# A change to a kernel

A Trainium2 kernel in raw Bass. Each change is traced through the code before it is run; then its result is given, and at the end why.

## The inputs

From the reference program:

~~~python
D_MODEL = 2048
BATCH = 1
SEQ = 256
DEPTH = 1
N_DIFF_HEADS = 8
DIFF_QK_DIM = 64
DIFF_V_DIM = 2 * DIFF_QK_DIM
N_DSA_HEADS = 8
DSA_HEAD_DIM = 128
N_IDX_HEADS = 16
IDX_DIM = 64
INDEX_TOPK = 256
D_FF = ((8 * D_MODEL // 3 + 255) // 256) * 256
ROPE_THETA = 500000.0
ROPE_FRACTION = 4
Q_BLOCK = 128
ADA_CHUNKS = 6
RMS_EPS = 1e-6
DIFF_Q = N_DIFF_HEADS * 2 * DIFF_QK_DIM
DIFF_K = N_DIFF_HEADS * 2 * DIFF_QK_DIM
DIFF_V = N_DIFF_HEADS * DIFF_V_DIM
DSA_Q = N_DSA_HEADS * DSA_HEAD_DIM
DSA_K = DSA_HEAD_DIM
DSA_V = DSA_HEAD_DIM
IDX_Q = N_IDX_HEADS * IDX_DIM
IDX_K = IDX_DIM
IDX_W = N_IDX_HEADS
PROJ_SIZES = (DIFF_Q, DIFF_K, DIFF_V, DSA_Q, DSA_K, DSA_V, IDX_Q, IDX_K, IDX_W)
PROJ_TOTAL = sum(PROJ_SIZES)
MIX_WIDTH = DIFF_V + N_DSA_HEADS * DSA_HEAD_DIM
GRID_W = 64
N_META = 16
EPS = 1e-6
NEG_INF = -1e30
NA_HEADS = 8
NA_HEAD_DIM = 128
NA_WIN_ROWS = 8
NA_WIN_COLS = 16
NA_COL_BLOCK = 16
NA_KEY_COLS = NA_COL_BLOCK + NA_WIN_COLS
MLA_HEADS = 8
MLA_Q_RANK = 512
def setup_inputs(seed=0):
    out = dict(first_inputs(seed))
    for name, value in second_inputs(seed + 1).items():
        if name != "x":
            out[name + "_2"] = value
    return out
def setup_inputs(seed=0):
    import zlib
    import numpy as np
    out = dict(_drawn_inputs(seed))
    spreads = {}
    factors = {'g_ffn_post': 3.429,
     'lambda_q1': 8.0,
     'na_q_g_2': 3.783,
     'na_k_g_2': 3.006,
     'na_meta_bias_2': 11.905,
     'mla_cq_g_2': 4.405,
     'mla_q_g_2': 4.319,
     'mla_k_g_2': 4.763,
     'conv_b_2': 30.433,
     'na_rpb_2': 5.655,
     'na_out_g_2': 2.758,
     'mla_out_g_2': 2.79,
     'ffn_norm_g_2': 4.083}
    for name, (base, spread) in spreads.items():
        noise = np.random.default_rng([zlib.crc32(name.encode()), seed]).standard_normal(out[name].shape)
        drawn = base * np.exp(spread * noise) if base else spread * noise
        out[name] = __import__('jax').numpy.asarray(drawn.astype(out[name].dtype))
    for name, factor in factors.items():
        out[name] = (out[name] * factor).astype(out[name].dtype)
    return out
~~~

## The kernel

This version passes the check below. Parts that the changes do not touch are left out, as marked.

~~~python
from contextlib import ExitStack
import math
import numpy as np
import concourse.bass as bass
from concourse import mybir
from concourse.alu_op_type import AluOpType as ALU
F32 = mybir.dt.float32
F32R = mybir.dt.float32r
I32 = mybir.dt.int32
ACT = mybir.ActivationFunctionType
AX = mybir.AxisListType.X
P = 128
D = 2048
KT = D // P
S = 256
META = 16
N2 = S + META
NC = S + 2
FF = 5632
FT = FF // P
COLS = 512
UK = 4
# ... lines 23 to 31 left out
TOPK = 64
LAM_INIT = 0.8 - 0.6
EPS = 1e-6
# ... lines 35 to 45 left out
V_GAPOST, V_GFPRE, V_GFPOST, V_MIX, V_FFN, V_CONVB = 128, 144, 160, 176, 192, 208
# ... lines 47 to 79 left out
    first = np.clip(q - 8, 0, 48)
# ... lines 81 to 95 left out
BLOCKS_OUT1 = BLOCKS_IN1 + 4
BLOCKS_IN2 = BLOCKS_OUT1 + 22 + 4 + 8
BLOCKS_UP = BLOCKS_IN2 + 8
BLOCKS_NA = BLOCKS_UP + 4
BLOCKS_OUT2 = BLOCKS_NA + 4
BLOCKS_ALL = BLOCKS_OUT2 + 22 + 4
FREED_IN2 = BLOCKS_IN2 - 11
FREED_UP = BLOCKS_UP - 11
FREED_NA = BLOCKS_NA - 11
# ... lines 105 to 109 left out
ADA_ORDER = [0, 4, 1, 5, 2, 6, 3, 7, *range(8, 24)]
# ... lines 111 to 131 left out
class Count:
    def __init__(self, at=0):
        self.at, self.i, self.per = at, None, 0
    def enter(self, i, per):
        self.i, self.per, self.start = i, per, self.at
    def leave(self, times):
        assert self.at - self.start == self.per, (self.at - self.start, self.per)
        self.at, self.i = self.start + self.per * times, None
    def value(self, more=0, every=1):
        n = (self.at + more) // every
        return n if self.i is None or not self.per else n + self.i * (self.per // every)
# ... lines 143 to 146 left out
        self.eng, self.sem, self.n = eng, sem, Count()
    def __call__(self, *links):
        for ins in links:
# ... lines 150 to 152 left out
def program(nc, a):
    with ExitStack() as ctx:
        def sem(name):
            return ctx.enter_context(nc.semaphore(name))
        cursor = [2208]
        def place(name, shape, dt=F32, at=None):
            size = 4 * int(np.prod(shape[1:]))
            if at is None:
                at, cursor[0] = cursor[0], (cursor[0] + size + 31) // 32 * 32
            return nc.alloc_sbuf_tensor_at(name, shape, dt, offset=at)
# ... lines 163 to 171 left out
        x_res = place("x_res", [P, KT, N2])
        x_hi_at = cursor[0]
        x_hi = place("x_hi", [P, KT, N2], F32R)
        x_lo_at = cursor[0]
        x_lo = place("x_lo", [P, KT, N2], F32R)
        branch_f = place("branch_f", [P, KT, S], at=x_hi_at)
# ... lines 178 to 180 left out
        hid_lo = place("hid_lo", [P, FT, S], F32R)
        arena_end = cursor[0]
# ... lines 183 to 190 stand in the diff
        rstd = place("rstd", [P, 4])
        newton = place("newton", [P, 2, 4])
# ... lines 193 to 211 left out
        (mrow, mrow_t, zq, zr), _ = over(acc_at, ("mrow", [8, N2]), ("mrow_t", [P, 3, 8]), ("zq", [P, 8, 8]),
                                         ("zr", [P, 8, 8]))
# ... lines 214 to 225 left out
        (rope_s, rope_c), _ = over(sheets_at, ("rope_s", [P, 2, 2, S]), ("rope_c", [P, 2, 2, S]))
        xtok = place("xtok", [P, 2, D], at=vtok_at)
        (packs, lam_in, pos_i), _ = over(sheets_at, ("packs", [P, 4, P]), ("lam_in", [P, 4, 64]),
                                         ("pos_i", [P, S], I32))
        staged = [place(f"staged{i}", [P, UK * COLS], at=(x_hi_at if i < 4 else arena) + 8192 * (i % 4))
                  for i in range(8)]
        (branch_a, branch_a_ssq), _ = over(arena, ("branch_a", [P, KT, S]),
                                           ("branch_a_ssq", [P, 2, S]))
        branch_f_ssq = place("branch_f_ssq", [P, 2, S], at=x_lo_at + 4 * D)
        res2_ssq = place("res2_ssq", [P, 2, NC], at=arena)
        (proj2, vtok2, sheets2, turned2, na_out, mla_out), end = over(
            arena, ("proj2", [P, 43, N2]), ("vtok2", [P, 3, 8, P]), ("sheets2", [P, 3, 2, N2]),
            ("turned2", [P, 2, 3 * S]), ("na_out", [P, 8, NC]), ("mla_out", [P, 8, NC]))
        assert end <= arena_end, end - arena_end
        sq_wide = place("sq_wide", [P, 7, N2], at=end - 4 * 8 * NC)
        stat2 = place("stat2", [16, 2, N2], at=end - 4 * 2 * 8 * NC - 4 * 2 * 3 * S)
        na_out_ssq = place("na_out_ssq", [P, 2, NC], at=x_hi_at + 4 * 14 * N2)
        mla_out_ssq = place("mla_out_ssq", [P, 2, NC], at=x_hi_at + 4 * 14 * N2)
# ... lines 244 to 246 left out
        (rope_s2, rope_c2), _ = over(arena + 43 * N2 * 4 + 12288, ("rope_s2", [64, 2, N2]),
                                     ("rope_c2", [64, 2, N2]))
        out_tok = place("out_tok", [P, 2, COLS], at=arena)
        bank = [ctx.enter_context(nc.psum_tensor(f"bank{i}", [P, COLS], F32)) for i in range(8)]
# ... lines 251 to 258 left out
        tile_done = sem("tile_done")
        bank_freed = sem("bank_freed")
# ... lines 261 to 276 left out
        n_presum = sem("norm_presummed")
        n_sq, n_col, n_rstd, n_bc, n_app, n_hi, n_lo = (sem("norm_" + s) for s in (
# ... lines 279 to 285 left out
        h_scored, h_masked, h_exp, h_normed, h_turned, h_copied, h_out, h_taken, h_low = (
            sem("head_" + s) for s in ("scored", "masked", "exp", "normed", "turned", "copied", "out", "taken", "low"))
        m_query, m_scored, m_masked, m_exp, m_normed, m_turned, m_copied, m_out, m_taken = (
# ... lines 289 to 294 stand in the diff
        conv_ready, silu_ready, hid_high, hid_low = (sem("conv_ready"), sem("silu_ready"), sem("hidden_high"),
                                                     sem("hidden_low"))
# ... lines 297 to 313 stand in the diff
            at["split"] += len(uses) if split else 0
        def g_col(v, rows=P):
            return vec[0:rows, v:v + 1]
        def one(rows=P):
            return cst[0:rows, C_ONE:C_ONE + 1]
# ... lines 319 to 325 left out
        norm("attn_pre", S, D, [[x_res[:, t, 0:S] for t in range(KT)]],
             [(0, x_res[:, t, 0:S], gain[:, 0, t:t + 1], x_hi[:, t, 0:S], x_lo[:, t, 0:S],
               mod[:, SH_A + t:SH_A + t + 1]) for t in range(KT)], True, given=x_sum)
        norm("diff", S, P, [[dout[:, h, :]] for h in range(8)],
# ... lines 330 to 344 stand in the diff
                   proj2[:, first_tile + t, :]) for t in range(4)])
        latents = [proj2[:, T2_CQ + t, :] for t in range(6)]
        norm("latent", N2, 512, [latents[0:4], latents[4:6] * 2],
# ... lines 348 to 363 stand in the diff
            if g < 8:
# ... lines 365 to 371 stand in the diff
            if name == "diff":
                return bank[4 + g // 2][0:rows, S * (g % 2):S * (g % 2) + n]
# ... lines 374 to 376 left out
        def norm_end(name, what):
            n = norms[name]
            return n["first"][what] + {"norm": 1, "group": len(n["groups"]), "use": len(n["uses"]),
                                       "split": len(n["uses"]), "col": 1 if n["presum"] is not None else
                                       sum(len(g) for g in n["groups"]) + (n["shared"] is not None)}[what]
# ... lines 382 to 398 left out
        def rope_at(buf, r, src):
            rows, width = src.shape[0], int(np.prod(src.shape[1:]))
# ... lines 401 to 404 left out
        K16 = [(4 * q, 4) for q in range(4)]
        K_O = K16[2:] + K16[:2]
        K44 = [(4 * q, 4) for q in range(8)] + [(32 + 3 * q, 3) for q in range(4)]
        FOUR = [P] * 4
# ... lines 409 to 412 left out
        def unit(w, k, c0, nc_=COLS):
            k0, nk = k
# ... lines 415 to 418 left out
        def _(sp):
# ... lines 420 to 431 left out
            def loop(times, per, body):
                with sp.Fori(0, times) as i:
                    u.enter(i, per)
                    body(i)
                    u.leave(times)
# ... lines 437 to 458 left out
            def out1(i, ahead):
                for q in range(4):
                    ada(q, (i + ADA_OUT1) * COLS)
                    if q < 3:
                        load(*unit("w_o", K_O[q + 1], i * COLS))
                load(*ahead)
# ... lines 465 to 476 left out
            def down(w, i, ahead):
                for k in K44[1:]:
                    load(*unit(w, k, i * COLS))
                if ahead:
                    load(*ahead)
# ... lines 482 to 515 left out
        def _(pool):
# ... lines 517 to 520 left out
            added_up = Count()
            chain = Chain(pool, pool_chain)
            def presum_start(name):
                both = norms[name]["presum"]
                pool.memset(both[:, 0, :], 0.0).then_inc(n_presum, 1)
                added_up.at += 1
            def presum(name, src):
                both, n = norms[name]["presum"], norms[name]["n"]
                pool.wait_ge(n_presum, added_up.value())
                chain(pool.tensor_tensor(both[:, 1, 0:n], src, src, ALU.mult))
                pool.tensor_tensor(both[:, 0, 0:n], both[:, 0, 0:n], both[:, 1, 0:n], ALU.add).then_inc(n_presum, 1)
# ... lines 532 to 545 stand in the diff
                        pool.wait_ge(hid_high, (i + before) * 4 + m + 1)
                        hi, lo = (x[:, bass.ds(i * 4 + m, 1), :].rearrange("p a n -> p (a n)")
                                  for x in (hid_hi, hid_lo))
                        pool.tensor_tensor(lo, gpad[:, m, 0:S], hi, ALU.subtract).then_inc(hid_low, 1)
# ... lines 550 to 574 left out
            def rotate_cos(which, after):
                steps, first = TURNS[which]
                after()
                for j, (src, _, cos, _, _, _) in enumerate(steps):
# ... lines 579 to 581 left out
                    pool.tensor_tensor(rope_at(rope_buf(which, 1, src), r, src), src, cos,
# ... lines 583 to 588 stand in the diff
            for r, (src, sin, cos, _, _, _) in enumerate(turns1):
# ... lines 590 to 623 left out
            for k in range(6):
                pool.wait_ge(lat_high, k + 1)
                pool.tensor_tensor(x_lo[:, 8 + k, :], latents[k], x_hi[:, 8 + k, :], ALU.subtract).then_inc(lat_low, 1)
# ... lines 627 to 633 stand in the diff
            presum_heads("na_out", na_out, 16, 2)
# ... lines 635 to 638 left out
            rotate_cos("query", lambda: pool.wait_ge(bank_freed, 4 + 4 * (FREED_IN2 + 4)))
            pool.wait_ge(tile_done, 4 + 4 * BLOCKS_UP)
# ... lines 641 to 651 left out
        def _(act):
            d, su, t, ad, ur = Count(), Count(), Count(4), Count(), Count()
            def split(width=UK * COLS, skip=0, used=0, tiles=None):
# ... lines 655 to 664 left out
            def quarters(name, last=4):
                return lambda j: highs(name, 4 * j - 4, 4 * j) if j <= last else None
# ... lines 667 to 673 left out
            def take(m, fn, inc=1):
                act.wait_ge(tile_done, t.value(m + 1))
                fn(bank[m]).then_inc(bank_freed, inc)
            def loop(times, pers, body):
                pers = (pers[0], pers[0] - pers[0] // pers[4], *pers[1:4])
                counts = (d, su, t, ad, ur)
                with act.Fori(0, times) as i:
                    for c, per in zip(counts, pers):
                        c.enter(i, per)
                    body(i)
                    for c in counts:
                        c.leave(times)
# ... lines 686 to 742 left out
            def square_into(name, j, src):
                n, ring = norms[name], square_ring(name)
                slots = ring.shape[1]
                read = n["first"]["col"] + max(j - slots + 1, 0)
                if read:
                    act.wait_ge(n_col, read)
                act.activation(ring[0:src.shape[0], j % slots, 0:n["n"]], src, ACT.Square).then_inc(n_sq, 1)
            def squares(name, after=None, part=None):
                n = norms[name]
                j = n["first"]["sq"]
                shared = [[n["shared"]]] if n["shared"] is not None else []
                for g, group in enumerate(n["groups"] + shared):
                    for k, src in enumerate(group):
                        if part is not None and g != part:
                            j += 1
                            continue
                        if after:
                            after(j - n["first"]["sq"])
                        square_into(name, j - n["first"]["sq"], src)
                        j += 1
# ... lines 763 to 881 left out
            def heads(g0, g1):
                exps(g0)
                for g in range(g0, g1):
# ... lines 885 to 897 left out
                        take_out(g - 1)
# ... lines 899 to 917 stand in the diff
                    act.wait_ge(hid_low, i * 4 + m + 1)
                    take(m, lambda b: act.activation(gpad[:, m, 0:S], b[:, 0:S], ACT.Silu))
                t.at += 4
                if with_ada:
                    take_ada(bank[7][:, 0:4])
                split_block(4)
                for m in range(4):
                    act.wait_ge(up_freed, 4 + i * 4 + m + 1)
                    act.activation(hid_hi[:, bass.ds(i * 4 + m, 1), :].rearrange("p a n -> p (a n)"),
                                   gpad[:, m, 0:S], ACT.Copy).then_inc(hid_high, 1)
                t.at += 4
            mlp1(0, quarters("ffn_pre"))
            loop(4, (8, 8, 1, 12, 4), lambda i: mlp1(i + 1, with_ada=True))
            loop(6, (8, 8, 0, 8, 4), lambda i: mlp1(i + 5))
# ... lines 932 to 950 stand in the diff
                               accum_out=mstat[:, 1:2]).then_inc(m_exp, 1)
            def meta_turned(q):
# ... lines 953 to 955 left out
                act.activation(mrow_t[0:META, 2, :], bank[6][0:META, 16:24], ACT.Copy).then_inc(m_copied, 1)
# ... lines 957 to 1020 left out
            heads(24, 32)
# ... lines 1022 to 1027 stand in the diff
                    act.wait_ge(hid_low, (i + 11) * 4 + m + 1)
                    act.wait_ge(tile_done, t.value(m + 1))
                    act.activation(gpad[:, m, 0:1], bank[m][:, S:S + 1], ACT.Copy)
                    act.activation(gpad[:, m, 1:S + 1], bank[m][:, 0:S], ACT.Copy).then_inc(bank_freed, 1)
# ... lines 1032 to 1063 left out
        def _(dve):
# ... lines 1065 to 1073 left out
            def loop(times, pers, body):
                counts = (d, ur, chain.n)
                with dve.Fori(0, times) as i:
                    for c, per in zip(counts, pers):
                        c.enter(i, per)
                    body(i)
                    for c in counts:
                        c.leave(times)
# ... lines 1082 to 1126 left out
            def statistics(name, half=None):
                n = norms[name]
# ... lines 1129 to 1135 stand in the diff
                    v, h = (x[0:groups, 0:cols] for x in ((stat2[:, 0, :], stat2[:, 1, :]) if square_ring(name) is sq_wide
                                                          else (tmp[:, 0, :], tmp[:, 1, :])))
                    y = rstd_rows[0:groups, 0:cols]
                if half != 1:
                    if n["given"] is not None:
# ... lines 1141 to 1155 stand in the diff
                            dve.wait_ge(n_lo, first["split"])
                        chain(dve.tensor_scalar(v, sum_bank(name)[0:groups, 0:cols], 1.0 / n["dim"], EPS, ALU.mult,
# ... lines 1158 to 1160 left out
                for it in range(3):
# ... lines 1162 to 1165 left out
                    ins = dve.scalar_tensor_tensor(y, h, 1.5, y, ALU.add, ALU.mult)
                    if it == 2:
# ... lines 1168 to 1174 stand in the diff
                    _, _, _, hi, lo, shift = n["uses"][k]
                    dve.wait_ge(n_hi, first["split"] + k + 1)
                    t = tmp[:, (first["split"] + k) % 2, 0:n["n"]]
                    if shift is None:
                        dve.tensor_tensor(lo, t, hi, ALU.subtract).then_inc(n_lo, 1)
                    else:
                        dve.scalar_tensor_tensor(lo, t, shift, hi, ALU.add, ALU.subtract).then_inc(n_lo, 1)
                seen = -1
                for k, use in list(enumerate(n["uses"]))[k0:k1]:
                    g, src, gcol = use[0:3]
                    if g != seen:
                        dve.wait_ge(n_bc, first["group"] + (g | 1 if name == "diff" else g) + 1)
                        seen = g
                    if n["split"] and first["split"] + k >= 2:
                        dve.wait_ge(n_lo, first["split"] + k - 1)
                    rows = src.shape[0]
# ... lines 1191 to 1196 stand in the diff
                    low(k1 - 1)
            statistics("attn_pre")
# ... lines 1199 to 1201 left out
            def quarters(name, last=4):
                return lambda q: apply(name, 4 * q, 4 * q + 4) if q < last else None
            def ada_beside(s, q):
# ... lines 1205 to 1208 left out
                else:
                    before = ada_unit_at(s, q - 1)
# ... lines 1211 to 1382 left out
            def out1(i, before=None):
                for q in range(4):
                    if before:
                        before(q)
                    ada_unit(q, i + ADA_OUT1)
                    rest()
            out1(0, lambda q: apply("diff", 4 * q - 4, 4 * q) if q in (1, 2) else None)
            loop(3, (4, 8, 12), lambda i: out1(i + 1))
            modulation(32, 80, 20)
            chain(dve.tensor_tensor(gain[:, 1, :], mod[:, GT_A:GT_A + KT], vec[:, V_GAPOST:V_GAPOST + KT], ALU.mult))
# ... lines 1393 to 1399 stand in the diff
                    if before:
                        before(q)
                    if ada_block is not None and q < 4:
                        ada_unit(q, ada_block)
                    rest()
                for m in range(4):
                    dve.wait_ge(tile_done, (BLOCKS_OUT1 + 2) * 4 + i * 8 + m + 1)
                    dve.tensor_tensor(gpad[:, m, 0:S], bank[4 + m][:, 0:S], gpad[:, m, 0:S], ALU.mult).then_inc(
                        up_freed, 1)
# ... lines 1409 to 1411 left out
            def down1(i):
                for j in range(1, 13):
                    rest(3 * COLS if 8 <= j < 12 else UK * COLS)
            loop(4, (12, 12, 0), down1)
# ... lines 1416 to 1422 stand in the diff
                    dve.wait_ge(bias_turned, j + 1)
                    dst = bias_na[:, :, :, :].rearrange("p h r c -> p (h r) c")[:, 8 * j:8 * j + 8, :]
                    dve.tensor_tensor(dst, bank[4 + j % 2][:, :].rearrange("p (r c) -> p r c", r=8),
                                      cst[:, C_COL:C_COL + 64].unsqueeze(1).broadcast_to([P, 8, 64]),
                                      ALU.add).then_inc(bias_ready, 1)
# ... lines 1428 to 1577 left out
            def mlp2(i, before=None):
# ... lines 1579 to 1616 left out
        def _(pe):
            d, t, up, ur = Count(), Count(), Count(), Count()
            def loop(times, pers, body):
                with pe.Fori(0, times) as i:
                    for c, per in zip((d, t, ur, up), (*pers, 0)[0:4]):
                        c.enter(i, per)
                    body(i)
# ... lines 1624 to 1630 stand in the diff
                    if ready:
                        ready(j)
                    pe.wait_ge(raw_free[ur.at % RAW], ur.rounds())
                    wh, wl_ = (w[ps][:, 0:nk * width].rearrange("p (k c) -> p k c", k=nk) for w in (w_hi, w_lo))
                    for m, r in enumerate(rows):
                        if j == 0:
                            free, c_ = (up_freed, up) if base else (bank_freed, t)
                            pe.wait_ge(free, c_.value(m + 1))
                            if bank7 is not None and m == 3:
                                pe.wait_ge(ada_copied, bank7)
                        c = slice(cols[m], cols[m] + r)
# ... lines 1642 to 1647 stand in the diff
                            ins = pe.matmul(out, wl_[:, k, c], hi(k0 + k), start=False, stop=z)
                        if j == len(units) - 1:
                            ins.then_inc(tile_done, 1 if m < len(rows) - 1 else 5 - len(rows))
# ... lines 1651 to 1659 left out
            def xs(n):
                return (lambda k: x_hi[:, k, 0:n]), (lambda k: x_lo[:, k, 0:n])
# ... lines 1662 to 1701 left out
            def ada_sum(b, out=bank[4]):
                pe.wait_ge(raw_free[(ur.at - 1) % RAW], ur.value(3, RAW))
                pe.wait_ge(ada_copied, b)
                for j in range(4):
                    ins = pe.matmul(out[:, j:j + 1], ada_acc[:, P * j:P * j + P], one(), start=True, stop=True)
                ins.then_inc(ada_cols, 1)
# ... lines 1708 to 1719 stand in the diff
                    if name in ("mla_q", "mla_k"):
                        pe.wait_ge(n_rstd, first["norm"])
                    elif first["use"]:
                        pe.wait_ge(n_app, first["use"])
# ... lines 1724 to 1734 left out
                    if n["shared"] is not None:
                        pe.wait_ge(n_sq, j + 1)
                        rows = n["shared"].shape[0]
                        pe.matmul(sum_bank(name)[0:groups, 0:cols], one(rows).broadcast_to([rows, groups]),
                                  ring[0:rows, (j - first["sq"]) % ring.shape[1], 0:cols], start=False,
                                  stop=True).then_inc(n_col, 1)
            def spread(name, g0=0, g1=None):
                n = norms[name]
                first, cols, width, groups = n["first"], n["n"], blocks(n["n"]), len(n["groups"])
                used = [u[0] for u in n["uses"]]
                pe.wait_ge(n_rstd, first["norm"] + 1)
# ... lines 1746 to 1752 stand in the diff
                    else:
                        ins = pe.matmul(spread_row(name, g, P, cols), ident[0:groups, g:g + 1].broadcast_to([groups, P]),
                                        rstd_rows[0:groups, 0:cols], start=True, stop=True)
                    ins.then_inc(n_bc, 1)
            def sums(name):
                collect(name)
                spread(name)
            def quarters(name, skip=0):
                n = norms[name]
                def ready(j):
                    if j >= skip:
                        pe.wait_ge(n_lo, n["first"]["split"] + 4 * (j - skip) + 4)
                return ready
            def rotate_rows(r):
                src, _, _, rot, _, dst = turns1[r]
# ... lines 1768 to 1780 left out
            for u in range(44):
# ... lines 1782 to 1790 left out
                if n == 7:
                    s = ADA_IN1 + 2 * part + 1
                    last = ada_unit_at(s, 3)
# ... lines 1794 to 1972 left out
            def diff_normed(j):
                if j == 1:
                    spread("diff")
                elif j > 1:
                    pe.wait_ge(n_lo, norms["diff"]["first"]["split"] + 4 * (j - 1))
            def out1(i, ready=None):
                dense(K_O, FOUR, *xs(S), S, step=2, ready=ready)
                ada_sum(i + ADA_OUT1)
            pe.wait_ge(ada_copied, ADA_OUT1)
            ur.at = UNIT_OUT1
            out1(0, diff_normed)
# ... lines 1984 to 2012 stand in the diff
                pe.wait_ge(m_query, q + 1)
# ... lines 2014 to 2016 left out
                if q:
                    for h in range(8):
# ... lines 2019 to 2027 stand in the diff
                        if j >= 2:
# ... lines 2029 to 2045 left out
                elif i == 7 and q == 3:
                    pe.wait_ge(bank_freed, 4 + 4 * (FREED_IN2 - 1))
                    pe.wait_ge(m_masked, 1)
# ... lines 2049 to 2055 stand in the diff
            pe.wait_ge(n_app, norm_end("latent", "use"))
            heads(16, 24)
            def rotate2(r):
                src, _, _, rot, _, dst = (turns2k + turns2q)[r - len(turns1)]
# ... lines 2060 to 2112 left out
            for i in range(4):
                dense(K16[0:2], FOUR, *xs(NC), NC, ready=lambda q: out2_beside(i, q))
# ... lines 2115 to 2132 stand in the diff
                    pe.wait_ge(y_copied, q - 1)
                for j in range(4):
# ... lines 2135 to 2137 left out
INPUTS = ["x", "c", "positions", "w_ada", "b_ada", "g_attn_pre", "g_attn_post", "g_ffn_pre", "g_ffn_post", "w_in",
# ... lines 2139 to 2142 left out
def kernel(**inputs):
# ... lines 2144 to 2147 left out
    given = {name: np.ascontiguousarray(inputs[name]) for name in INPUTS}
# ... lines 2149 to 2156 left out
~~~

## The check

Each version is built for the chip and then run in the instruction-level simulator with its race detector on. The run must end, and the outputs must be finite and agree with the reference within bounds. A version can fail by a data race, a semaphore race, a deadlock, NaN or inf, wrong values, a read of memory that it has not written, or a refusal by the build. The simulator fills memory that was never written with NaN and refuses most reads of bytes that still belong to an earlier tile. The race detector takes semaphore waits and drains, with what follows from them, as order. Queue order serves between TensorE's matmuls and transposes, except in the row-tile case below; on another engine it does not order a compute instruction's write after an earlier compute instruction's read, whatever the distance. It also counts as data races, when nothing orders them, two engines on one PSUM bank and 32-partition quadrant, reads included; two matmuls from different row tiles of one tiling mode into one bank and quadrant; and two Pool instructions in which different Q7 cores both read or both write the same 16 partitions, the cores being counted from each operand's start partition. A wait on an engine's compute instruction covers its earlier compute instructions. Most reads of SBUF or PSUM bytes last written under another tensor's name are refused, padding included.

## Change 1, to the kernel above

~~~diff
--- before.py
+++ after.py
@@ -183,8 +183,12 @@
         cst = place("cst", [P, C_WIDTH])
         vec = place("vec", [P, 4 * P])
         mod = place("mod", [P, 96])
+        sq_at = cursor[0]
         sq = place("sq", [P, 2, N2])
+        tmp_at = cursor[0]
         tmp = place("tmp", [P, 2, N2])
+        assert tmp_at == sq_at + 4 * 2 * N2
+        sq4 = place("sq4", [P, 4, N2], at=sq_at)
         csilu = place("csilu", [P, KT])
         gain = place("gain", [P, 2, KT])
         lamv = place("lamv", [P, 8])
@@ -289,6 +293,7 @@
             sem("meta_" + s) for s in ("query", "scored", "masked", "exp", "normed", "turned", "copied", "out",
                                        "taken"))
         added = sem("added")
+        added_dve = sem("added_by_vector")
         lat_high, lat_low = sem("latent_high"), sem("latent_low")
         rq_turned = sem("query_rstd_turned")
         rq_ready = sem("query_rstd_ready")
@@ -297,17 +302,22 @@
         bias_turned, bias_ready, kpe_ready = sem("bias_turned"), sem("bias_ready"), sem("kpe_ready")
         y_turned, y_copied, y_out = sem("y_turned"), sem("y_copied"), [sem("y_out0"), sem("y_out1")]
         dve_chain, pool_chain = sem("dve_chain"), sem("pool_chain")
+        DVE_ADDS = (1, 4, 7, 10, 13)
+        def added_before(t):
+            return sum(k not in DVE_ADDS for k in range(t))
         SH_A, SC_A, GT_A, SH_F, SC_F, GT_F = (KT * j for j in range(6))
         def blocks(n):
             return [(b, min(P, n - b)) for b in range(0, n, P)]
         norms, at = {}, dict(sq=0, col=0, presum=0, norm=0, group=0, use=0, split=0)
-        def norm(name, n, dim, groups, uses, split=False, presum=None, given=None, shared=None):
+        def norm(name, n, dim, groups, uses, split=False, presum=None, given=None, shared=None, direct=0,
+                 column=False):
             norms[name] = dict(n=n, dim=dim, groups=groups, uses=uses, split=split, presum=presum, given=given,
-                               shared=shared, first=dict(at))
+                               shared=shared, direct=direct, column=column or presum is not None or given is not None,
+                               first=dict(at))
             tiles = 0 if given is not None else sum(len(g) for g in groups) + (shared is not None)
-            at["sq"] += 0 if presum is not None else tiles
+            at["sq"] += direct if presum is not None else tiles
             at["col"] += 1 if presum is not None else tiles
-            at["presum"] += 1 + tiles if presum is not None else 0
+            at["presum"] += 1 + tiles - direct if presum is not None else 0
             at["norm"] += 1
             at["group"] += len(groups) if uses else 0
             at["use"] += len(uses)
@@ -330,15 +340,16 @@
              [(h, dout[:, h, :], lamv[:, 7:8], x_hi[:, h, 0:S], x_lo[:, h, 0:S], None) for h in range(8)], True)
         norm("attn_post", S, D, [[branch_a[:, t, :] for t in range(KT)]],
              [(0, branch_a[:, t, :], gain[:, 1, t:t + 1], branch_a[:, t, :]) for t in range(KT)], False,
-             branch_a_ssq)
+             branch_a_ssq, direct=4)
         norm("ffn_pre", S, D, [[x_res[:, t, 0:S] for t in range(KT)]],
              [(0, x_res[:, t, 0:S], gain[:, 0, t:t + 1], x_hi[:, t, 0:S], x_lo[:, t, 0:S],
-               mod[:, SH_F + t:SH_F + t + 1]) for t in range(KT)], True)
+               mod[:, SH_F + t:SH_F + t + 1]) for t in range(KT)], True, column=True)
         norm("ffn_post", S, D, [[branch_f[:, t, :] for t in range(KT)]],
              [(0, branch_f[:, t, :], gain[:, 1, t:t + 1], branch_f[:, t, :]) for t in range(KT)], False,
-             branch_f_ssq)
+             branch_f_ssq, direct=4)
         norm("mix", N2, D, [[x_res[:, t, :] for t in range(KT)]],
-             [(0, x_res[:, t, :], g_col(V_MIX + t), x_hi[:, t, :], x_lo[:, t, :], None) for t in range(KT)], True)
+             [(0, x_res[:, t, :], g_col(V_MIX + t), x_hi[:, t, :], x_lo[:, t, :], None) for t in range(KT)], True,
+             column=True)
         for part, first_tile in (("na_q0", 0), ("na_q1", 4), ("na_k0", 8), ("na_k1", 12)):
             norm(part, N2, P, [[proj2[:, first_tile + t, :]] for t in range(4)],
                  [(t, proj2[:, first_tile + t, :], g_col(V_NAQ if first_tile < 8 else V_NAK),
@@ -348,16 +359,16 @@
              [(t // 4, latents[t], g_col(V_CQG + t if t < 4 else V_CKVG + t - 4), latents[t]) for t in range(6)])
         norm("na_out", NC, 1024, [[na_out[:, t, :] for t in range(8)]],
              [(0, na_out[:, t, :], g_col(V_NAOUT + t), x_hi[:, t, 0:NC], x_lo[:, t, 0:NC], None)
-              for t in range(8)], True, na_out_ssq)
+              for t in range(8)], True, na_out_ssq, direct=1)
         norm("mla_q", N2, 192, [[qn(h), qr(h)] for h in range(8)], [])
         norm("mla_k", N2, 192, [[kn(h)] for h in range(8)],
              [u for h in range(8) for u in ((h, kn(h), g_col(V_MKN), kn(h)), (h, kpg, one(64), kr(h)))], shared=kpe)
         norm("mla_out", NC, 1024, [[mla_out[:, t, :] for t in range(8)]],
              [(0, mla_out[:, t, :], g_col(V_MLAOUT + t), x_hi[:, 8 + t, 0:NC], x_lo[:, 8 + t, 0:NC], None)
-              for t in range(8)], True, mla_out_ssq)
+              for t in range(8)], True, mla_out_ssq, direct=1)
         norm("ffn2", NC, D, [[x_res[:, t, 0:NC] for t in range(KT)]],
              [(0, x_res[:, t, 0:NC], g_col(V_FFN + t), x_hi[:, t, 0:NC], x_lo[:, t, 0:NC], None)
-              for t in range(KT)], True, res2_ssq)
+              for t in range(KT)], True, res2_ssq, direct=4)
         def value_bank(v):
             return bank[2 + 4 * (v % 2)] if v < 9 else bank[6 + v % 2]
         def out_bank(g):
@@ -365,7 +376,9 @@
                 return bank[3]
             return bank[1 if g % 2 else 3] if g < 16 else bank[4 * (g % 2) + 3]
         def square_ring(name):
-            return sq_wide if norms[name]["n"] == N2 and name != "mix" else sq
+            return sq if name == "diff" else sq_wide if norms[name]["n"] == N2 and name != "mix" else sq4
+        def column_bank(b):
+            return bank[(7, 6, 4)[b]]
         def sum_bank(name):
             return bank[5 if name == "diff" else 7]
         def spread_row(name, g, rows, n):
@@ -532,14 +545,14 @@
                 added_up.at += 1
             def presum_blocks(name, buf, freed):
                 n = norms[name]["n"]
-                with pool.Fori(0, 4) as i:
+                with pool.Fori(0, 3) as i:
                     added_up.enter(i, 4)
                     chain.n.enter(i, 4)
                     for m in range(4):
                         pool.wait_ge(bank_freed, 4 + 4 * freed + i * 4 + m + 1)
                         presum(name, buf[:, bass.ds(i * 4 + m, 1), 0:n].rearrange("p a n -> p (a n)"))
-                    added_up.leave(4)
-                    chain.n.leave(4)
+                    added_up.leave(3)
+                    chain.n.leave(3)
             def hidden_lows(before):
                 with pool.Fori(0, 11) as i:
                     for m in range(4):
@@ -583,6 +596,8 @@
                                        ALU.mult).then_inc(r_cos, 1)
             def add_branch(name, branch, first):
                 for t in range(KT):
+                    if t in DVE_ADDS:
+                        continue
                     pool.wait_ge(n_app, norms[name]["first"]["use"] + t + 1)
                     pool.tensor_tensor(x_res[:, t, 0:S], x_res[:, t, 0:S], branch[:, t, :],
                                        ALU.add).then_inc(added, 1)
@@ -627,7 +642,7 @@
             def presum_heads(name, out, g0, meta):
                 presum_start(name)
                 pool.wait_ge(m_taken, meta)
-                for h in range(8):
+                for h in range(7):
                     pool.wait_ge(h_taken, g0 + h + 1)
                     presum(name, out[:, h, :])
             pool.wait_ge(tile_done, 4 + 4 * BLOCKS_IN2)
@@ -899,19 +914,37 @@
                     if g >= 16 and g == g0:
                         meta_turned(g0 // 8 - 2)
                 take_out(g1 - 1)
+                if g1 > 16:
+                    name, out = ("na_out", na_out) if g1 == 24 else ("mla_out", mla_out)
+                    act.wait_ge(h_taken, g1)
+                    act.wait_ge(m_taken, g1 // 4 - 4)
+                    square_into(name, 0, out[:, 7, :])
             heads(0, 16)
             ur.at, ad.at = UNIT_OUT1, ADA_OUT1
             split(tiles=0)
-            def out1(i, before=None):
+            def take_branch(branch, i, m, ssq):
+                if ssq:
+                    act.wait_ge(tile_done, t.value(m + 1))
+                    square_into(ssq, m, bank[m][:, 0:S])
+                take(m, lambda b: act.activation(branch[:, bass.ds(i * 4 + m, 1), :].rearrange(
+                    "p a n -> p (a n)"), b[:, 0:S], ACT.Copy))
+            def out1(i, before=None, ssq=None):
                 split_block(4, skip=1, before=before)
                 for m in range(4):
-                    take(m, lambda b: act.activation(branch_a[:, bass.ds(i * 4 + m, 1), :].rearrange(
-                        "p a n -> p (a n)"), b[:, 0:S], ACT.Copy))
+                    take_branch(branch_a, i, m, ssq)
                 t.at += 4
                 take_ada()
             out1(0, lambda j: highs("diff", 4 * j - 8, 4 * j - 4) if j in (2, 3) else None)
-            loop(3, (4, 4, 1, 8, 4), lambda i: out1(i + 1))
-            squares("ffn_pre", lambda j: act.wait_ge(added, j + 1))
+            loop(2, (4, 4, 1, 8, 4), lambda i: out1(i + 1))
+            out1(3, ssq="attn_post")
+            def squares_of_sums(name, before):
+                def after(t):
+                    if t in DVE_ADDS:
+                        act.wait_ge(added_dve, before * len(DVE_ADDS) + DVE_ADDS.index(t) + 1)
+                    else:
+                        act.wait_ge(added, before * (KT - len(DVE_ADDS)) + added_before(t) + 1)
+                squares(name, after)
+            squares_of_sums("ffn_pre", 0)
             def mlp1(i, before=None, with_ada=False):
                 split_block(4, skip=1 if with_ada else 0, before=before)
                 for m in range(4):
@@ -932,19 +965,20 @@
             act.wait_ge(tile_done, 4 + 4 * (BLOCKS_OUT1 + 22))
             act.dma_start(xmeta[0:1, :], a["meta_tokens_2"][META - 1:META, :]).then_inc(meta_in, 16)
             act.dma_start(xmeta[1:META, :], a["meta_tokens_2"][0:META - 1, :]).then_inc(meta_in, 16)
-            def down1(i):
+            def down1(i, ssq=None):
                 split_block(12)
                 for m in range(4):
-                    take(m, lambda b: act.activation(branch_f[:, bass.ds(i * 4 + m, 1), :].rearrange(
-                        "p a n -> p (a n)"), b[:, 0:S], ACT.Copy))
+                    take_branch(branch_f, i, m, ssq)
                 t.at += 4
-            loop(4, (12, 4, 0, 12, 12), down1)
+            down1(0)
             for g in range(KT // 8):
                 act.wait_ge(x_turned, 8 + g + 1)
                 act.activation(x_res[:, 8 * g:8 * g + 8, S:N2], bank[5 + g % 2][:, 0:8 * META].rearrange(
                     "p (t n) -> p t n", t=8), ACT.Copy).then_inc(x_copied, 1)
+            loop(2, (12, 4, 0, 12, 12), lambda i: down1(i + 1))
+            down1(3, ssq="ffn_post")
             act.wait_ge(x_copied, 10)
-            squares("mix", lambda j: act.wait_ge(added, KT + j + 1))
+            squares_of_sums("mix", 1)
             def meta_exp(q, n):
                 act.wait_ge(m_masked, q + 1)
                 act.activation(mrow[:, 0:n], mrow[:, 0:n], ACT.Exp, bias=mstat[:, 0:1],
@@ -1022,6 +1056,10 @@
             out2(0, lambda q: highs("mla_out", 4 * q - 4, 4 * q))
             for i in range(1, 4):
                 out2(i)
+            act.wait_ge(n_lo, norm_end("mla_out", "split"))
+            for m in range(4):
+                act.wait_ge(bank_freed, 4 + 4 * (FREED_NA + 3) + m + 1)
+                square_into("ffn2", m, x_res[:, 12 + m, 0:NC])
             def mlp2(i, before=None):
                 split_block(4, before=before)
                 for m in range(4):
@@ -1129,7 +1167,7 @@
                 first, cols, groups = n["first"], n["n"], len(n["groups"])
                 if n["given"] is not None:
                     v, h, y = newton[:, 0, 0:2], newton[:, 1, 0:2], rstd[:, 0:2]
-                elif n["presum"] is not None:
+                elif n["column"]:
                     k = len(blocks(cols))
                     v, h, y = newton[:, 0, 0:k], newton[:, 1, 0:k], rstd[:, 0:k]
                 else:
@@ -1141,15 +1179,10 @@
                         dve.wait_ge(x_summed, 2)
                         dve.wait_ge(cleared, 3)
                         chain(dve.tensor_scalar(v, n["given"][:, :], 1.0 / n["dim"], EPS, ALU.mult, ALU.add))
-                    elif n["presum"] is not None:
+                    elif n["column"]:
                         dve.wait_ge(n_col, norm_end(name, "col"))
-                        full, last = cols // P, cols % P
-                        links = [dve.tensor_scalar(v[:, 0:full], bank[7][:, 0:full], 1.0 / n["dim"], EPS, ALU.mult,
-                                                   ALU.add)]
-                        if last:
-                            links.append(dve.tensor_scalar(v[0:last, full:k], bank[7][0:last, full:k], 1.0 / n["dim"],
-                                                           EPS, ALU.mult, ALU.add))
-                        chain(*links)
+                        chain(*[dve.tensor_scalar(v[0:bn, b:b + 1], column_bank(b)[0:bn, 0:1], 1.0 / n["dim"], EPS,
+                                                  ALU.mult, ALU.add) for b, (_, bn) in enumerate(blocks(cols))])
                     else:
                         dve.wait_ge(n_col, norm_end(name, "col"))
                         if first["split"] and square_ring(name) is sq:
@@ -1168,7 +1201,7 @@
                         ins.then_inc(n_rstd, 1)
                     else:
                         chain(ins)
-            def apply(name, k0=0, k1=None):
+            def apply(name, k0=0, k1=None, add=False):
                 n = norms[name]
                 first, k1 = n["first"], len(n["uses"]) if k1 is None else k1
                 def low(k):
@@ -1191,6 +1224,10 @@
                     dst = tmp[:, (first["split"] + k) % 2, 0:n["n"]] if n["split"] else use[3]
                     dve.scalar_tensor_tensor(dst, src, gcol, spread_row(name, g, rows, n["n"]), ALU.mult,
                                              ALU.mult).then_inc(n_app, 1)
+                    if add and k - 1 in DVE_ADDS:
+                        dve.wait_ge(n_app, first["use"] + k)
+                        dve.tensor_tensor(x_res[:, k - 1, 0:S], x_res[:, k - 1, 0:S], n["uses"][k - 1][1],
+                                          ALU.add).then_inc(added_dve, 1)
                     if n["split"] and k > k0:
                         low(k - 1)
                 if n["split"]:
@@ -1393,7 +1430,8 @@
             chain(dve.scalar_tensor_tensor(gain[:, 0, :], mod[:, SC_F:SC_F + KT], 1.0, vec[:, V_GFPRE:V_GFPRE + KT],
                                            ALU.add, ALU.mult))
             statistics("attn_post")
-            apply("attn_post")
+            dve.wait_ge(bank_freed, 4 + 4 * BLOCKS_OUT1)
+            apply("attn_post", add=True)
             statistics("ffn_pre")
             def mlp1(i, before=None, ada_block=None):
                 for q in range(8):
@@ -1416,7 +1454,8 @@
             modulation(80, 96, 24)
             chain(dve.tensor_tensor(gain[:, 1, :], mod[:, GT_F:GT_F + KT], vec[:, V_GFPOST:V_GFPOST + KT], ALU.mult))
             statistics("ffn_post")
-            apply("ffn_post")
+            dve.wait_ge(bank_freed, 4 + 4 * (FREED_IN2 - 8))
+            apply("ffn_post", add=True)
             statistics("mix")
             def bias_tiles(j0):
                 for j in (j0, j0 + 1):
@@ -1624,7 +1663,7 @@
                     for c in (d, t, ur, up):
                         c.leave(times)
             def dense(units, rows, hi, lo, n, cols=None, width=COLS, step=1, last_unit=True, base=0, ready=None,
-                      bank7=None):
+                      bank7=None, tile_ready=None):
                 cols = cols or [P * m for m in range(len(rows))]
                 for j, (k0, nk) in enumerate(units):
                     ps = d.at % SPLIT
@@ -1642,6 +1681,8 @@
                         out = bank[base + m][0:r, 0:n]
                         for k in range(nk):
                             a0 = j == 0 and k == 0
+                            if tile_ready and m == 0:
+                                pe.wait_ge(n_lo, norms[tile_ready]["first"]["split"] + 4 * j + k + 1)
                             z = j == len(units) - 1 and k == nk - 1
                             pe.matmul(out, wh[:, k, c], hi(k0 + k), start=a0, stop=False)
                             pe.matmul(out, wh[:, k, c], lo(k0 + k), start=False, stop=False)
@@ -1708,12 +1749,22 @@
             def collect(name, part=None):
                 n = norms[name]
                 first, cols, width, groups = n["first"], n["n"], blocks(n["n"]), len(n["groups"])
-                if n["presum"] is not None:
-                    pe.wait_ge(n_presum, first["presum"] + 1 + len(n["groups"][0]))
-                    for b, (b0, bn) in enumerate(width):
-                        ins = pe.matmul(bank[7][0:bn, b:b + 1], n["presum"][:, 0, b0:b0 + bn], one(), start=True,
-                                        stop=True)
-                    ins.then_inc(n_col, 1)
+                if n["column"]:
+                    def columns(x, start, stop):
+                        for b, (b0, bn) in enumerate(width):
+                            ins = pe.matmul(column_bank(b)[0:bn, 0:1], x[:, b0:b0 + bn], one(), start=start, stop=stop)
+                        return ins
+                    direct = n["direct"] if n["presum"] is not None else len(n["groups"][0])
+                    if n["presum"] is not None:
+                        pe.wait_ge(n_presum, first["presum"] + 1 + len(n["groups"][0]) - direct)
+                        columns(n["presum"][:, 0, :], True, False)
+                    else:
+                        pe.wait_ge(n_rstd, first["norm"])
+                    for k in range(direct):
+                        pe.wait_ge(n_sq, first["sq"] + k + 1)
+                        ins = columns(sq4[:, k % 4, :], n["presum"] is None and k == 0, k == direct - 1)
+                        if n["presum"] is None or k == direct - 1:
+                            ins.then_inc(n_col, 1)
                 else:
                     j, last = first["sq"], first["sq"] + sum(len(g) for g in n["groups"]) - (n["shared"] is None)
                     ring = square_ring(name)
@@ -1746,7 +1797,7 @@
                 for g in range(g0, groups if g1 is None else g1):
                     if g >= 4 and name != "diff":
                         pe.wait_ge(n_app, first["use"] + len([u for u in used if u <= g - 4]))
-                    if n["presum"] is not None or n["given"] is not None:
+                    if n["column"]:
                         for b, (b0, bn) in enumerate(width):
                             ins = pe.matmul(spread_row(name, 0, P, cols)[:, b0:b0 + bn], rstd[0:bn, b:b + 1].broadcast_to([bn, P]),
                                             ident[0:bn, 0:bn], start=True, stop=True)
@@ -1984,29 +2035,33 @@
             loop(3, (4, 4, 8), lambda i: out1(i + 1))
             sums("attn_post")
             sums("ffn_pre")
-            def mlp1(i, ready=None, ada_block=None):
-                dense(K16, FOUR, *xs(S), S, ready=ready, step=1 if ada_block is None else 2)
+            def mlp1(i, tile_ready=None, ada_block=None):
+                dense(K16, FOUR, *xs(S), S, tile_ready=tile_ready, step=1 if ada_block is None else 2)
                 if ada_block is not None:
                     pe.wait_ge(up_freed, up.value(4))
                     ada_sum(ada_block, bank[7])
                 dense(K16, FOUR, *xs(S), S, base=4, bank7=None if ada_block is None else ada_block + 1)
-            mlp1(0, quarters("ffn_pre"))
+            mlp1(0, "ffn_pre")
             loop(4, (8, 4, 12, 4), lambda i: mlp1(i + 1, ada_block=i + ADA_MLP1))
             loop(6, (8, 4, 8, 4), lambda i: mlp1(i + 5))
-            pe.wait_ge(hid_low, 4 + FT)
             def down(i, **more):
                 dense(K44, FOUR, lambda k: hid_hi[:, k, :], lambda k: hid_lo[:, k, :], S, **more)
-            loop(4, (12, 4, 12), down)
-            sums("ffn_post")
+            def hidden_ready(before):
+                def ready(j):
+                    k0, nk = K44[j]
+                    pe.wait_ge(hid_low, 4 + before + k0 + nk)
+                return ready
+            down(0, ready=hidden_ready(0))
             pe.wait_ge(meta_in, 32)
-            pe.wait_ge(n_app, norm_end("ffn_post", "use"))
             for g in range(KT // 8):
                 for j in range(8):
                     c = P * (8 * g + j)
                     ins = pe.transpose(bank[5 + g % 2][:, META * j:META * j + META], xmeta[:, c:c + P],
                                        ident[0:META, 0:META])
                 ins.then_inc(x_turned, 1)
+            loop(3, (12, 4, 12), down)
             pe.wait_ge(x_copied, 10)
+            sums("ffn_post")
             sums("mix")
             V2 = [proj2[:, T2_V + h, :] for h in range(8)]
             def meta_scores(q, n, out):
@@ -2019,9 +2074,7 @@
                         ins = pe.matmul(out[0:8, 0:n], zr[0:64, h, :], kr(h), start=False, stop=h == 7)
                 ins.then_inc(m_scored, 1)
             def in2_beside(i, q):
-                if i == 0:
-                    pe.wait_ge(n_lo, norms["mix"]["first"]["split"] + 4 * q + 4)
-                elif i == 1 and q:
+                if i == 1 and q:
                     if q == 1:
                         pe.wait_ge(bias_in, 16 * 16)
                     for j in (2 * q - 2, 2 * q - 1):
@@ -2049,7 +2102,7 @@
                     turn_values(9, V2[0:4], True)
             for i in range(8):
                 dense(K16, TAIL2 if in2_width(i) < COLS else FOUR, *xs(N2), N2, width=in2_width(i),
-                      ready=lambda q: in2_beside(i, q))
+                      ready=lambda q: in2_beside(i, q), tile_ready="mix" if i == 0 else None)
             pe.wait_ge(bank_freed, 4 + 4 * FREED_IN2)
             turn_values(13, V2[4:8], True)
             pe.wait_ge(v_copied, 17)
@@ -2115,18 +2168,19 @@
             pe.wait_ge(n_app, norm_end("mla_k", "use"))
             meta_scores(1, N2, bank[7])
             heads(24, 32)
+            pe.wait_ge(h_taken, 32)
             sums("mla_out")
-            dense(K16[2:4], FOUR, *xs(NC), NC, ready=quarters("mla_out"))
+            dense(K16[2:4], FOUR, *xs(NC), NC, tile_ready="mla_out")
             for i in range(1, 4):
                 dense(K16[2:4], FOUR, *xs(NC), NC)
             sums("ffn2")
-            def mlp2(i, ready=None):
-                dense(K16, FOUR, *xs(NC), NC, ready=ready)
+            def mlp2(i, tile_ready=None):
+                dense(K16, FOUR, *xs(NC), NC, tile_ready=tile_ready)
                 dense(K16, FOUR, *xs(S), S, base=4)
-            mlp2(0, quarters("ffn2"))
+            mlp2(0, "ffn2")
             loop(10, (8, 4, 8, 4), lambda i: mlp2(i + 1))
-            pe.wait_ge(hid_low, 4 + 2 * FT)
-            loop(4, (12, 4, 12), down)
+            down(0, ready=hidden_ready(FT))
+            loop(3, (12, 4, 12), down)
             pe.wait_ge(bank_freed, 4 + 4 * FREED_ALL)
             for q in range(8):
                 if q >= 2:
~~~

### Trace

1. Hunks in order.
- `sq4` [P,4,N2] is laid over `sq` and `tmp`.
- Semaphore `added_dve`, list `DVE_ADDS`, and `norm` fields `direct`/`column` are added.
- Direct counts are 4 for attn_post, ffn_post and ffn2, and 1 for na_out and mla_out. ffn_pre and mix become column norms.
- `square_ring` returns `sq4` for more norms, and `column_bank` is 7, 6, 4.
- Pool presums 3 blocks or 7 heads, and skips five adds.
- ACT squares the direct tiles.
- DVE statistics use columns; DVE does five adds and gains two `bank_freed` waits.
- PE gets `tile_ready`, a new `collect`, `hidden_ready`, earlier meta transposes, and an `h_taken` wait.

2. Does the overlay match its bytes? `sq` takes 4*2*272 = 2176 bytes, which is 68*32, so no padding arises and the assert holds. `sq4` slots 0 and 1 are `sq`, and slots 2 and 3 are `tmp`. PE reads `sq4` only after ACT writes it under that name, and `diff` still uses `sq` for both.

3. Can ACT overwrite `tmp` while it is still read?
- attn_post: slots 2 and 3 are written after `tile_done` of the last out1 block. PE's block 0 waited in `diff_normed` up to n_lo split+8, which is all of diff. n_lo follows n_hi, so both ACT and DVE reads of `tmp` are done.
- ffn_post: `tile_done` of down1(3) follows mlp1, whose first dense waits for all 16 lows.
- ffn2: `act.wait_ge(n_lo, norm_end("mla_out", "split"))` is explicit.
- In the other direction, DVE writes `tmp` for ffn_pre and mix only after `n_col` reaches its end, so PE has read every slot. Closed.

4. Ring reuse: `read = first["col"] + max(j - 3, 0)`. For ffn_pre, j=0 waits for earlier columns, j=4 for first+1, j=15 for first+12. `collect` increments once per tile for a non-presum column norm, so slot j%4 is free. For direct norms j is at most 3, so only earlier columns are needed, and a single increment at the end matches `col += 1`.

5. Counts. attn_post presum: 1+16-4 = 13, and Pool posts 1 memset plus 3*4 = 13. na_out: 1+8-1 = 8, and Pool posts 1+7. PE waits first+1+12 or first+1+7. `n_sq` grows by 4 or 1, the number of `square_into` calls. The Fori count uses `leave(3)` on both counters.

6. Adds. Pool posts 11 per norm. For t=15, `added_before` is 10, so ACT waits 11, or 22 for mix. For t=13, `added_dve` is 5, then 10. In `apply`, tile k-1 is added after the wait on n_app first+k; k=14 adds tile 13, so all five are issued. The later norm's DVE reads of `x_res` follow n_col, n_sq and both add semaphores. Pool and DVE touch distinct tiles.

7. Is the branch fully written before DVE overwrites it in place? The presum no longer covers tiles 12 to 15, and the square comes before the copy. The new wait `4 + 4 * BLOCKS_OUT1` covers all copies. For ffn_post, freed blocks are OUT1+11+4; FREED_IN2-8 = OUT1+34-11-8 = OUT1+15. Equal.

8. PSUM columns. Each partition block has its own bank, so interleaved accumulation groups do not clear each other; the Trainium skill's PSUM page says a first matmul clears bits over a whole bank and quadrants. ffn_pre and mix wait `n_rstd` before rewriting bank 7, so the previous statistics read is done. Banks 6 and 4 must not hold the preceding norm's spread row, which DVE is still reading. The deciding lines 374 to 376 of `spread_row` are left out. The old order made the transposes into banks 5 and 6 wait for ffn_post's n_app, and the column banks skip 5, which is consistent with a spread in bank 5 but does not prove it.

9. Head norms. The presum now stops at head 7 of 8, so bank 7 could be written while the last output is taken: `out_bank(31)` is bank 7. PE gains `pe.wait_ge(h_taken, 32)`. For na_out, head 23 is also in bank 7, and no matching wait is printed. The code between `heads(16, 24)` and that `collect` is left out, so the up projections and their waits on ACT's takes may order it; this stays open. ACT's `m_taken` wait is 24//4-4 = 2, which equals Pool's existing argument, and 32 gives 4. Who increments it is not printed.

10. Statistics. mix has widths 128, 128, 16 and outputs [0:16,0:1]; na_out has 128, 128, 2. `newton` and `rstd` have four columns. Only rows 0 to 15 of column 2 are written at mix; later Newton steps span three columns, and earlier code had the same partial last column with 2 rows. The clearing lines are left out, though `cleared` is waited for.

11. Meta transposes moved after `down(0)`. Banks 5 and 6 were last read by DVE's up product; `hid_low` follows `hid_high`, which follows `up_freed`, and `hidden_ready(0)` at j=11 waits 4+41+3 = 48, all 44 tiles. ACT runs down1(0), then the copies, then loop(2), then down1(3). PE runs down(0), transposes, loop(3), then waits x_copied 10. The orders match, and the meta loads are issued before down1(0). No cycle appears.

12. `hidden_ready` at j=0 waits 8, at j=7 36, at j=8 39. hid_low is posted in tile order. `tile_ready` at unit j, k waits split+4j+k+1, so the last is split+16, or split+8 for `K16[2:4]`. ACT performs quarter j-1's highs before it splits unit j, so the PE release that unit j's split waits for is not needed by those highs. The removed mix wait in `in2_beside` is replaced by `tile_ready="mix"` for i=0.

13. ffn2 squares wait `4 + 4*(FREED_NA+3)+m+1`, the release of tile 12+m in the fourth out2 block, where FREED_NA counts blocks through the na half. The reads therefore follow the residual add if, as the presum arrangement indicates, that release is posted by the add. PE's direct loop then waits n_sq for four squares.

14. Weighing: every printed count agrees and each overlay reuse is ordered. The riskiest new access is ACT's write of `sq4` slots 2 and 3 over `tmp`, closed by n_lo through PE's `tile_done` or the explicit wait. What remains is bank timing in unseen lines, chiefly na_out's columns in bank 7 and the spread bank; a data race would come first there. The forecast is a pass.

Verdict before the run: it passes the check (chance of passing: 77 in 100).

### Result

The version passed the check.

## Why change 1 passed

A near version failed with a data race:

~~~text
RaceCondition: Single-core race (core 0)
READ(branch_f_60) without proper synchronization with prior op WRITE(branch_f_60) which is Activation instruction #671, but this READ is only synchronized with Activation instructions through #670.
Prior Instruction I-3299 : ACT Activation wait:S[tile_done]>=300 out=[dt.float32@branch_f_60_set+3840:[[4096, 128], [1, 256]]] in=[dt.float32@bank3_set:[[512, 128], [1, 256]], 0, 1, 0] func=ActivationFunctionType.Copy  update:S[bank_freed]++1
[cut]
~~~

From that version to this one (the hunks that bear on the fault; 5 others are left out):

~~~diff
--- before.py
+++ after.py
@@ -1434,4 +1431,5 @@
                                            ALU.add, ALU.mult))
             statistics("attn_post")
+            dve.wait_ge(bank_freed, 4 + 4 * BLOCKS_OUT1)
             apply("attn_post", add=True)
             statistics("ffn_pre")
@@ -1457,4 +1455,5 @@
             chain(dve.tensor_tensor(gain[:, 1, :], mod[:, GT_F:GT_F + KT], vec[:, V_GFPOST:V_GFPOST + KT], ALU.mult))
             statistics("ffn_post")
+            dve.wait_ge(bank_freed, 4 + 4 * (FREED_IN2 - 8))
             apply("ffn_post", add=True)
             statistics("mix")
~~~

The weakest place is the in-place `apply` on `branch_f`. In the passing kernel before the change, Pool's presum waited on `bank_freed` for every tile, PE waited on `n_presum`, and so DVE's statistics followed all sixteen ACT copies. Now tiles 12 to 15 are squared straight from PSUM, and `take_branch` issues `square_into` before the copy. `n_sq`, then `n_col`, then DVE therefore covers the square of tile 15 but not its copy.

The near version ran that way. The blamed write, at +3840 = 15*256 from bank 3, is tile 15's Copy, Activation #671, and the READ is ordered only through #670. Number 670 is likely its square; the message does not print the reading instruction, which is likely DVE's `apply` of tile 15.

`dve.wait_ge(bank_freed, 4 + 4 * (FREED_IN2 - 8))` supplies the order: FREED_IN2 - 8 is BLOCKS_OUT1 + 15, the 11 + 4 blocks released after out1, so the last copy is included. The deciding rule is the check's: only semaphore waits and drains, with what follows from them, order two engines. The skill likewise has engines meet only through semaphores. attn_post received the matching wait; the message does not show it failing, and no run with either wait alone is shown.

On a chip. No chip run of this version is shown, and a pass in the simulator leaves that open.

The trace in hindsight. The forecast was right. Step 7 decided it: "the presum no longer covers tiles 12 to 15, and the square comes before the copy", closed by the new wait, with both counts equal at BLOCKS_OUT1 + 15. Steps 8, 9, 10 and 13 rested on left-out lines: `spread_row`, the code between `heads(16, 24)` and the na_out collect, the clearing of `newton`, and which instruction releases the out2 banks. The pass settles those doubts for the simulator's check only. The open bank 7 doubt about head 23 in step 9 is not a race in the passing version, though the line that orders it is not printed.

To carry over. When a statistic is taken from the PSUM source instead of the stored copy, check that a later in-place pass over the copy still waits for the copy itself, since the statistic's semaphore may stop one instruction short.
